# A change to a kernel

A Trainium2 kernel in Tile. Each change is traced through the code before it is run; then its result is given, and at the end why.

## The inputs

From the reference program:

~~~python
D_MODEL = 1024
BATCH = 1
SEQ = 1024
DEPTH = 2
MEM_LEN = 256
N_MIXERS = 4
GROUP_WIDTH = D_MODEL // N_MIXERS
HEAD_DIM = 64
GROUP_HEADS = GROUP_WIDTH // HEAD_DIM
Q_BLOCK = 128
RET_CHUNK = 128
RET_THETA = 10000.0
CONV_WIDTH = 4
LRU_C = 8.0
RWKV_W_RANK = 64
RWKV_A_RANK = 64
RWKV_V_RANK = 32
RWKV_G_RANK = 128
RWKV_GN_EPS = 64e-5
XATTN_HEADS = 4
XATTN_HEAD_DIM = D_MODEL // XATTN_HEADS
D_FF = 4 * D_MODEL
NORM_EPS = 1e-6
FOX_WIDTH = 3 * GROUP_WIDTH + GROUP_HEADS
LRU_WIDTH = 2 * GROUP_WIDTH
RWKV_WIDTH = 3 * GROUP_WIDTH + RWKV_W_RANK + RWKV_A_RANK + RWKV_G_RANK
RET_WIDTH = 4 * GROUP_WIDTH
FOX_OFF = 0
LRU_OFF = FOX_OFF + FOX_WIDTH
RWKV_OFF = LRU_OFF + LRU_WIDTH
RET_OFF = RWKV_OFF + RWKV_WIDTH
IN_WIDTH = RET_OFF + RET_WIDTH
kernel_name = 'hybrid_parallel_heads_decoder'
F32 = jnp.float32
~~~

The reference program's inputs, by name, type and shape:

~~~text
x: float32 [1, 1024, 1024]
mem: float32 [1, 256, 1024]
norm_mix_pre: float32 [2, 1024]
norm_mix_post: float32 [2, 1024]
norm_xa_pre: float32 [2, 1024]
norm_xa_post: float32 [2, 1024]
norm_mem: float32 [2, 1024]
norm_mlp_pre: float32 [2, 1024]
norm_mlp_post: float32 [2, 1024]
w_in: float32 [2, 1024, 3332]
w_out: float32 [2, 1024, 1024]
fox_f_bias: float32 [2, 4]
lru_conv_w: float32 [2, 4, 256]
lru_conv_b: float32 [2, 256]
lru_ra_w: float32 [2, 4, 64, 64]
lru_ra_b: float32 [2, 256]
lru_ri_w: float32 [2, 4, 64, 64]
lru_ri_b: float32 [2, 256]
lru_lambda: float32 [2, 256]
rwkv_mu: float32 [2, 1024]
rwkv_w0: float32 [2, 256]
rwkv_w2: float32 [2, 64, 256]
rwkv_a0: float32 [2, 256]
rwkv_a2: float32 [2, 64, 256]
rwkv_g2: float32 [2, 128, 256]
rwkv_k_k: float32 [2, 256]
rwkv_k_a: float32 [2, 256]
rwkv_r_k: float32 [2, 4, 64]
rwkv_gn_w: float32 [2, 256]
rwkv_gn_b: float32 [2, 256]
rwkv_v0: float32 [1, 256]
rwkv_v1: float32 [1, 256, 32]
rwkv_v2: float32 [1, 32, 256]
ret_gn_w: float32 [2, 256]
xa_wq: float32 [2, 1024, 1024]
xa_wk: float32 [2, 1024, 1024]
xa_wv: float32 [2, 1024, 1024]
xa_wo: float32 [2, 1024, 1024]
mlp_w1: float32 [2, 1024, 4096]
mlp_w2: float32 [2, 4096, 1024]
~~~

## The kernel

This version passes the check below. Parts that the changes do not touch are left out, as marked.

~~~python
from contextlib import ExitStack
import concourse.bass as bass
import concourse.tile as tile
from concourse import mybir
F32 = mybir.dt.float32
F32R = mybir.dt.float32r
BF16 = mybir.dt.bfloat16
AF = mybir.ActivationFunctionType
ALU = mybir.AluOpType
AX = mybir.AxisListType
PSUM = bass.MemoryType.PSUM
DRAM = bass.MemoryType.DRAM
D = 1024
S = 1024
MEM = 256
L = 2
G = 256
FF = 4096
EPS = 1e-6
GN_EPS = 64e-5
NT = S // 128
PP = {}
XN = 2
LAG = 2
N0, N1, LRU_N, RET0 = 3, 3, 3, 20
def _pp_layout():
    off = 0
    for name, n in (
        ("mu", 8), ("w0", 2), ("a0", 2), ("k_k", 2), ("k_a", 2), ("r_k", 2), ("v0", 2),
        ("conv_w", 8), ("conv_b", 2), ("ra_b", 2), ("ri_b", 2), ("lam", 2), ("ret_w", 2),
        ("gn_w", 4), ("gn_b", 4), ("f_b", 4),
    ):
        PP[name] = (off, n)
        off += n
    return off
NPP = _pp_layout()
def seq(*gens):
    for g in gens:
        yield from g
def alternate(*gens):
    gens = list(gens)
    while gens:
        gens = [g for g in gens if next(g, gens) is not gens]
        yield
class Kern:
    def __init__(self, ctx, tc, I, out):
        self.tc = tc
        self.nc = tc.nc
        self.I = I
        self.out = out
        pool = lambda name, **kw: ctx.enter_context(tc.tile_pool(name=name, **kw))
        self.cst = pool("cst", bufs=1)
        self.sm = pool("sm", bufs=2)
        self.big = pool("big", bufs=1)
        self.ps = pool("ps", bufs=1, space=PSUM)
        self.dr = pool("dr", bufs=1, space=DRAM)
        self.n = 0
        self.regctx = None
        self.nb = {"h": 16, "r": 16, "wr": 2, "wh": 5, "wl": 5, "x": 2, "xs": 2, "g": 2}
        self.npb = {"d": 2, "u": 4, "r": 2}
    def nm(self, s):
        self.n += 1
        return f"{s}_{self.n}"
    def open_region(self, name):
        if self.regctx is not None:
            self.regctx.close()
        self.regctx = ExitStack()
        self.reg = self.regctx.enter_context(self.tc.tile_pool(name=self.nm("reg" + name), bufs=1, reuse_waits="tile"))
    def slot(self, tag, shape=(128, 1024), dtype=F32, name="t"):
        return (self.reg if tag == "r" else self.big).tile(list(shape), dtype, name=self.nm(name), tag=tag, bufs=self.nb[tag])
    def psum(self, tag, shape=(128, 512), name="p"):
        full = self.ps.tile([128, 512], F32, name=self.nm(name), tag="ps_" + tag, bufs=self.npb[tag])
        n = 1
        for s in shape[1:]:
            n *= s
        ap = full[0:shape[0], 0:n]
        if len(shape) == 3:
            ap = ap.rearrange("p (a b) -> p a b", a=shape[1])
        elif len(shape) == 4:
            ap = ap.rearrange("p (a b c) -> p a b c", a=shape[1], b=shape[2])
        return ap
    def small(self, shape, tag, bufs=2):
        return self.sm.tile(list(shape), F32, name=self.nm(tag), tag=tag, bufs=bufs)
    def dram(self, shape, name):
        return self.dr.tile(list(shape), F32, name=self.nm(name), tag=self.nm("d" + name))
    def dma(self, out, in_):
        return self.nc.sync.dma_start(out, in_)
    def consts(self):
        nc = self.nc
        self.ident = self.cst.tile([128, 128], F32, name="ident")
        self.dma(self.ident, self.I["ident"])
        self.identb = self.cst.tile([128, 128], BF16, name="identb")
        nc.vector.tensor_copy(self.identb, self.ident)
        cm = self.slot("xs", (128, 128), name="cm")
        self.dma(cm, self.I["cmask"])
        self.cmaskb = self.cst.tile([128, 128], BF16, name="cmaskb")
        nc.vector.tensor_copy(self.cmaskb, cm)
        self.neghalf = self.cst.tile([128, 16], F32, name="neghalf")
        nc.vector.memset(self.neghalf, -0.5)
        self.pp = self.cst.tile([128, L, NPP], F32, name="pp")
        self.dma(self.pp, self.I["pp"].rearrange("l p n -> p l n"))
        self.pd = self.cst.tile([128, L, 24], F32, name="pd")
        pp, pd = self.pp, self.pd
        def col(name):
            o, n = PP[name]
            return pp[:, :, o:o + n]
        for i, name in enumerate(("w0", "a0", "v0", "ra_b", "ri_b", "ret_w")):
            nc.vector.tensor_scalar(pd[:, :, 2 * i:2 * i + 2], col(name), 0.5, None, ALU.mult)
        nc.vector.tensor_scalar(pd[:, :, 12:14], col("k_a"), -1.0, 1.0, ALU.mult, ALU.add)
        nc.vector.tensor_scalar(pd[:, :, 16:24], col("mu"), -1.0, 1.0, ALU.mult, ALU.add)
        lam = col("lam")
        t = self.small([128, L, 2], "lam0", 1)
        nc.scalar.activation(t, lam, AF.Abs)
        nc.scalar.activation(t, t, AF.Exp, scale=-1.0)
        nc.scalar.activation(t, t, AF.Ln, bias=1.0)
        m = self.small([128, L, 2], "lam1", 1)
        nc.vector.tensor_scalar(m, lam, 0.0, None, ALU.min)
        nc.vector.tensor_tensor(m, m, t, ALU.subtract)
        nc.vector.tensor_scalar(pd[:, :, 14:16], m, -2.0, None, ALU.mult)
    def par(self, l, name, i, rows=slice(0, 128)):
        o, n = PP[name]
        return self.pp[rows, l, o + i:o + i + 1]
    def half(self, l, name, i):
        o = 2 * ("w0", "a0", "v0", "ra_b", "ri_b", "ret_w").index(name)
        return self.pd[:, l, o + i:o + i + 1]
    def split(self, h, lo, src):
        self.nc.scalar.copy(h, src)
        self.nc.vector.tensor_tensor(lo, src, h, ALU.subtract)
    def wunit(self, src, n=1024, tags=("wh", "wl")):
        raw = self.slot("wr", name="wraw")
        self.dma(raw[:, 0:n], src)
        h = self.slot(tags[0], dtype=F32R, name="wh")
        lo = self.slot(tags[1], dtype=F32R, name="wl")
        self.split(h[:, 0:n], lo[:, 0:n], raw[:, 0:n])
        return h, lo
    def mm3(self, ps, wh, wl, xh, xl, first, last):
        mm = self.nc.tensor.matmul
        mm(ps, wh, xl, start=first, stop=False)
        mm(ps, wh, xh, start=False, stop=False)
        mm(ps, wl, xh, start=False, stop=last)
    def dense_fm_y(self, units, hT, evac, ahead=3):
        units = list(units)
        ws = [self.wunit(u) for _, u in units[0:ahead]]
        for i, (m, _) in enumerate(units):
            if i + ahead < len(units):
                ws.append(self.wunit(units[i + ahead][1]))
            wh, wl = (w.rearrange("p (k c) -> p k c", k=8) for w in ws[i])
            for half in (0, 1):
                ps = self.psum("d")
                for k in range(8):
                    xh, xl = hT[half][k // 2]
                    self.mm3(ps, wh[:, k], wl[:, k], xh[:, k % 2], xl[:, k % 2], k == 0, k == 7)
                    if k < 7:
                        yield
                evac(m, half, ps)
                yield
    def mm3m(self, ps, xh, xl, wh, wl, first, last):
        mm = self.nc.tensor.matmul
        mm(ps, xl, wh, start=first, stop=False)
        mm(ps, xh, wh, start=False, stop=False)
        mm(ps, xh, wl, start=False, stop=last)
    def dense_fm(self, units, hT, evac, group=4, halves=(0, 1), ws=None):
        units = list(units)
        for g0 in range(0, len(units), group):
            if ws is None or g0:
                ws = [self.wunit(u) for _, u in units[g0:g0 + group]]
            for half in halves:
                for j, (m, _) in enumerate(units[g0:g0 + group]):
                    wh, wl = (w.rearrange("p (k c) -> p k c", k=8) for w in ws[j])
                    ps = self.psum("d")
                    for k in range(8):
                        xh, xl = hT[half][k // 2]
                        self.mm3(ps, wh[:, k], wl[:, k], xh[:, k % 2], xl[:, k % 2], k == 0, k == 7)
                    evac(m, half, ps)
        return ws
    def rstd(self, ss, n, eps, k=1, ph=""):
        nc = self.nc
        t = self.small([128, max(k, 1)], "rs0" + ph, 3)
        nc.gpsimd.tensor_scalar(t[:, 0:k], ss, 1.0 / n, eps, ALU.mult, ALU.add)
        r = self.small([128, max(k, 1)], "rs1" + ph, 3)
        nc.gpsimd.tensor_tensor(r[:, 0:k], t[:, 0:k], self.neghalf[:, 0:k], ALU.pow)
        return r[:, 0:k]
    def gain(self, l, i):
        g = self.slot("g", name="gain")
        self.dma(g, self.I["gains"][l, i:i + 1, :].partition_broadcast(128))
        return g
    def new_hT(self, tag):
        r = []
        for half in range(2):
            r.append([
                tuple(self.slot(tag, (128, 2, 512), F32R, name="hT") for _ in range(2))
                for _ in range(4)
            ])
        return r
    def hT_half(self, tag):
        return [
            tuple(self.slot(tag, (128, 2, 512), F32R, name="hT") for _ in range(2))
            for _ in range(4)
        ]
    def scaled(self, x, g):
        nc = self.nc
        xs = self.slot("xs", name="xsn")
        ss = self.small([128, 1], "ssn", 3)
        nc.scalar.activation(xs, x, AF.Square, accum_out=ss)
        r = self.rstd(ss, D, EPS)
        nc.vector.scalar_tensor_tensor(xs, x, r, g, ALU.mult, ALU.mult)
        return xs
    def turn(self, xs, dst, c0, pst="u"):
        nc = self.nc
        for b in range(2):
            pt = self.psum(pst, (128, 4, 128), "pt")
            for j in range(4):
                k = 4 * b + j
                nc.tensor.transpose(pt[:, j, :], xs[:, k * 128:(k + 1) * 128], self.ident)
            for j in range(2):
                h, lo = dst(2 * b + j)
                self.split(h[:, :, c0:c0 + 128], lo[:, :, c0:c0 + 128], pt[:, 2 * j:2 * j + 2, :])
    def pre_norm(self, x, g, dst, c0):
        self.turn(self.scaled(x, g), dst, c0)
    def post_norm(self, ya, yb, x, g, pst="u"):
        nc = self.nc
        V = nc.vector
        ss = self.small([128, 2], "ssp", 3)
        jk = self.psum(pst, name="junk")
        nc.scalar.activation(jk, ya, AF.Square, accum_out=ss[:, 0:1])
        nc.scalar.activation(jk, yb, AF.Square, accum_out=ss[:, 1:2])
        s1 = self.small([128, 1], "ssq", 3)
        nc.gpsimd.tensor_tensor(s1, ss[:, 0:1], ss[:, 1:2], ALU.add)
        r = self.rstd(s1, D, EPS)
        for y, sl in ((ya, slice(0, 512)), (yb, slice(512, 1024))):
            V.tensor_tensor(y, y, g[:, sl], ALU.mult)
            V.scalar_tensor_tensor(x[:, sl], y, r, x[:, sl], ALU.mult, ALU.add)
    def turn_late(self, late, dst, tag, pst="u"):
        xs, tt = late.pop(0)
        half, c0 = tt // 4, (tt % 4) * 128
        if tt % 4 == 0:
            dst[half] = self.hT_half(tag)
        self.turn(xs, lambda kp: dst[half][kp], c0, pst)
    def load_x(self, xd, tt):
        x = self.slot("x", name="x")
        self.dma(x, xd[tt])
        return x
    def out_proj(self, w, src, gpost, gpre, xin, xout, tw, tag):
        ws = [[], []]
        def weights(n):
            for kp in range(4):
                u = self.wunit(w[n, kp], tags=("wh", "wl") if n == 0 else (tw, tw))
                ws[n].append(tuple(t.rearrange("p (k c) -> p k c", k=2) for t in u))
        weights(0)
        gp = gn = None
        dst, late = [None, None], []
        for half in range(2):
            ops, y0 = [], []
            for n in range(2):
                for j in range(4):
                    tt = 4 * half + j
                    if n == 0:
                        raw = self.slot("wr", (128, 8, 128), name="mraw")
                        for i in range(4):
                            self.dma(raw[:, 2 * i:2 * i + 2],
                                     src[i][:, :, 128 * tt:128 * tt + 128].rearrange("a p t -> p a t"))
                        mh, ml = (self.slot(tw, (128, 8, 128), F32R, name="mt") for _ in range(2))
                        self.split(mh, ml, raw)
                        ops.append((mh, ml))
                    elif ws[1] == []:
                        weights(1)
                        gp = self.gain(*gpost)
                        gn = self.gain(*gpre)
                    mh, ml = ops[j]
                    ps = self.psum("d" if n else "u")
                    for k in range(8):
                        wh, wl = ws[n][k // 2]
                        self.mm3m(ps, mh[:, k], ml[:, k], wh[:, k % 2], wl[:, k % 2], k == 0, k == 7)
                    if n == 0:
                        y0.append(ps)
                    else:
                        x = self.load_x(xin, tt)
                        self.post_norm(y0[j], ps, x, gp, "r")
                        self.dma(xout[tt], x)
                        late.append((self.scaled(x, gn), tt))
                    if len(late) > 2 or late and n == 0:
                        self.turn_late(late, dst, tag, "r")
        while late:
            self.turn_late(late, dst, tag, "r")
        return dst
    def first_norm(self):
        gn = self.gain(0, 0)
        xin = self.xd[0]
        dst = [None, None]
        for tt in range(NT):
            half, c0 = tt // 4, (tt % 4) * 128
            if tt % 4 == 0:
                dst[half] = self.hT_half("h")
            x = self.load_x(xin, tt)
            self.pre_norm(x, gn, lambda kp: dst[half][kp], c0)
        return dst
    def spill(self, dst, half, ps, st, scale=1.0):
        nc = self.nc
        if half == 0:
            st[0] = self.slot("xs", name="spl")
        nc.scalar.activation(st[0][:, 512 * half:512 * half + 512], ps, AF.Copy, scale=scale)
        if half == 1:
            self.dma(dst, st[0])
    def w_in_fm(self, l, units, hT, dsts, scale=1.0):
        nc = self.nc
        W = self.I["w_fm"]
        def evac(m, half, ps):
            st = self.slot("xs", (128, 512), name="spl")
            nc.scalar.activation(st, ps, AF.Copy, scale=scale)
            self.dma(dsts[m][:, 512 * half:512 * half + 512], st)
        yield from self.dense_fm_y([(i, W[l, m]) for i, m in enumerate(units)], hT, evac)
    def w_in_tm(self, hT, w, dst):
        nc = self.nc
        ws = [self.wunit(w[kp]) for kp in range(4)]
        ws = [tuple(t.rearrange("p (k c) -> p k c", k=2) for t in u) for u in ws]
        for tt in range(NT):
            half, c0 = tt // 4, (tt % 4) * 128
            ps = self.psum("d")
            for k in range(8):
                xh, xl = hT[half][k // 2]
                wh, wl = ws[k // 2]
                self.mm3m(ps, xh[:, k % 2, c0:c0 + 128], xl[:, k % 2, c0:c0 + 128], wh[:, k % 2], wl[:, k % 2],
                          k == 0, k == 7)
                if k < 7:
                    yield
            st = self.slot("xs", (128, 512), name="spt")
            nc.scalar.copy(st, ps)
            self.dma(dst[tt], st)
            yield
    def w_in_vf(self, l, hT, dst):
        nc = self.nc
        W = self.I["w_vf"]
# ... lines 333 to 337 left out
        for tt in range(NT):
            half, c0 = tt // 4, (tt % 4) * 128
            ps = self.psum("d", (128, 260))
            for k in range(8):
                xh, xl = hT[half][k // 2]
                wh, wl = ws[k]
                self.mm3m(ps, xh[:, k % 2, c0:c0 + 128], xl[:, k % 2, c0:c0 + 128], wh, wl, k == 0, k == 7)
                if k % 2:
                    yield
            st = self.slot("xs", (128, 260), name="spt")
            nc.scalar.copy(st, ps)
            self.dma(dst[tt], st)
            yield
    def q(self, shape=(128, 2, 256), name="rq", dtype=F32):
        return self.reg.tile(list(shape), dtype, name=self.nm(name), tag="q", bufs=32)
    def rwkv_setup(self, l, proj, vout, vfirst, mixd):
        st = dict(l=l, proj=proj, vout=vout, vfirst=vfirst, mixd=mixd)
        halo = self.small([128, 8, 1], f"halo{l}", 1)
        self.nc.vector.memset(halo, 0.0)
        M = self.small([128, 2, 64], "M", 2)
# ... lines 358 to 372 left out
    def rwkv_prep(self, st, qr, o):
        nc = self.nc
        V, A, P, T = nc.vector, nc.scalar, nc.gpsimd, nc.tensor
# ... lines 376 to 380 left out
        R = self.q
        BON = st["bon"]
# ... lines 383 to 415 left out
        A.activation(c2(cum), c2(cum), AF.Exp, scale=-1.0)
# ... lines 417 to 465 left out
        AR = [R((128, 4, 2, 64), name="AR") for _ in range(2)]
        BK = [R((128, 4, 2, 64), name="BK") for _ in range(2)]
# ... lines 468 to 500 left out
        X = [R((128, 4, 128), name="X") for _ in range(2)]
# ... lines 502 to 540 left out
    def rwkv_solve(self, st, o):
        nc = self.nc
        V, A, P, T = nc.vector, nc.scalar, nc.gpsimd, nc.tensor
        R = self.q
        Aa, td, qr = o["Aa"], o["td"], o["qr"]
        B = R((32, 2, 16, 16), name="Tb")
# ... lines 547 to 549 left out
        W = [R((128, 2, 2, 2, 64), name="W") for _ in range(2)]
# ... lines 551 to 608 left out
        flat = lambda ap: ap.rearrange("p a b -> p (a b)")
# ... lines 610 to 649 left out
    def rwkv_chain(self, st, o):
        nc = self.nc
        V, A, P, T = nc.vector, nc.scalar, nc.gpsimd, nc.tensor
        AR, Ar, X, Rs, W, AkV, pend = (o[n] for n in ("AR", "Ar", "X", "Rs", "W", "AkV", "pend"))
        M = st["M"]
        heads = [(ct, h, slice(64 * h, 64 * h + 64)) for ct in range(2) for h in range(2)]
        for c in range(4):
# ... lines 657 to 660 left out
            MP = self.small([128, 2, 64], "MP", 1)
            P.tensor_tensor(MP, M, pend[:, :, c:c + 1].to_broadcast([128, 2, 64]), ALU.mult)
            Z = self.small([128, 2, 64], "Z", 2)
# ... lines 664 to 682 left out
            M = st["M"] = Mn
            yield
    def rwkv_out(self, st, o):
        nc = self.nc
        V, A, P, T = nc.vector, nc.scalar, nc.gpsimd, nc.tensor
        l, qr = st["l"], o["qr"]
        c2 = lambda ap: ap.rearrange("p a b -> p (a b)")
        Y = o["AkV"]
# ... lines 691 to 716 left out
    def lru(self, l, proj, mixd):
        nc = self.nc
        V, A, P, T = nc.vector, nc.scalar, nc.gpsimd, nc.tensor
# ... lines 720 to 774 left out
    def ret(self, l, tmq, tmv, mixd):
        nc = self.nc
        V, A, P, T = nc.vector, nc.scalar, nc.gpsimd, nc.tensor
        H = lambda shape=(128, 512), name="re": self.q(shape, name)
# ... lines 779 to 877 left out
    def fox_gates(self, l, vfd):
        nc = self.nc
        V, A, P, T = nc.vector, nc.scalar, nc.gpsimd, nc.tensor
# ... lines 881 to 883 left out
        o, _ = PP["f_b"]
# ... lines 885 to 887 left out
        A.activation(e, e, AF.Exp, scale=-1.0)
        A.activation(e, e, AF.Ln, bias=1.0)
# ... lines 890 to 907 left out
    def fox(self, l, qkd, vfd, cd, mixd):
        nc = self.nc
        V, A, P, T = nc.vector, nc.scalar, nc.gpsimd, nc.tensor
        n = [0]
        def H(shape=(128, 1024), dtype=F32, name="fo"):
            n[0] += 1
            return self.slot("xgxg"[n[0] - 16] if 16 <= n[0] < 20 else "h", shape, dtype, name=name)
# ... lines 915 to 946 left out
        def row_max(h, b):
# ... lines 948 to 967 left out
            for j in range(4):
                T.transpose(pm[:, 128 * j:128 * j + 128], mc[:, j:j + 1], self.ident)
            bs = slice(512 * b, 512 * b + 512)
            A.copy(q2[96:97, bs], pm)
            V.tensor_tensor(q2[64:65, bs], pm, q2[96:97, bs], ALU.subtract)
            yield
        def values(ct, b):
            ot = self.q((128, 4, 2, 64), name="fot")
            for hh in range(2):
                h = 2 * ct + hh
                q1, q2, k1, k2 = qk[h]
                pT = []
                for kt in range(4 * b + 4):
                    pT.append(self.q((128, 512), name="fpt"))
                    q0 = max(0, 128 * kt - 512 * b)
                    ps = self.psum("u", (128, 512))
                    diag = kt >= 4 * b
                    ks, qs = slice(128 * kt, 128 * kt + 128), slice(512 * b + q0, 512 * b + 512)
                    T.matmul(ps[:, q0:512], k1[:, ks], q1[:, qs], start=True, stop=False)
                    T.matmul(ps[:, q0:512], k2[0:97, ks], q2[0:97, qs], start=False, stop=not diag)
                    if diag:
                        T.matmul(ps[:, q0:q0 + 128], self.cmaskb, self.identb, start=False, stop=True)
                    A.activation(pT[-1][:, q0:512], ps[:, q0:512], AF.Exp)
                    yield
                po = self.psum("u", (128, 4, 65))
                for j in range(4):
                    last = 4 * b + j
                    for kt in range(last + 1):
                        if kt % 4 == 3:
                            yield
                        T.matmul(po[:, j], pT[kt][:, 128 * j:128 * j + 128], vt[kt // 3][:, kt % 3, h],
                                 start=kt == 0, stop=kt == last)
                ri = self.small([128, 4, 1], "fri", 2)
                V.reciprocal(ri, po[:, :, 64:65])
                V.tensor_tensor(ot[:, :, hh], po[:, :, 0:64], ri.to_broadcast([128, 4, 64]), ALU.mult)
            py = self.psum("u", (128, 4, 128))
            for j in range(4):
                T.transpose(py[:, j], ot[:, j].rearrange("p a b -> p (a b)"), self.ident)
            ost = self.q((128, 512), name="fost")
            A.copy(ost, py.rearrange("p a b -> p (a b)"))
            self.dma(mixd[0][ct][:, 512 * b:512 * b + 512], ost)
        qk = [None] * 4
        for h in (0, 1):
            yield from load(h)
        yield "kv"
        for h in (2, 3):
            yield from load(h)
        rm = [[row_max(h, b) for b in range(2)] for h in range(4)]
        yield from seq(*rm[0], *rm[1])
        yield from alternate(seq(values(0, 0), values(0, 1)), seq(*rm[2], *rm[3]))
        yield from seq(values(1, 0), values(1, 1))
    def mem_kv(self, l, kd, vd):
        nc = self.nc
        V, A, P, T = nc.vector, nc.scalar, nc.gpsimd, nc.tensor
        gm = self.slot("xs", name="gain")
        self.dma(gm, self.I["gains"][l, 6:7, :].partition_broadcast(128))
        mT = [tuple(self.slot(tag, (128, 4, 256), F32R, name="mT") for tag in "xg") for _ in range(2)]
        for mt in range(2):
            x = self.slot("wr", name="mem")
            self.dma(x, self.I["mem"][128 * mt:128 * mt + 128])
            self.pre_norm(x, gm, lambda kp: tuple(t[:, 2 * (kp % 2):2 * (kp % 2) + 2, :] for t in mT[kp // 2]),
                          128 * mt)
        yield
        ws = [self.wunit(self.I["xa_wk"][l, m]) for m in range(3)]
        for m in range(8):
            if m + 3 < 8:
                ws.append(self.wunit(self.I["xa_wk"][l, m + 3]))
            wh, wl = (w.rearrange("p (k c) -> p k c", k=8) for w in ws[m])
            ps = self.psum("d", (128, 256))
            for k in range(8):
                xh, xl = mT[k // 4]
                self.mm3(ps, wh[:, k], wl[:, k], xh[:, k % 4], xl[:, k % 4], k == 0, k == 7)
                if k % 2:
                    yield
            st = self.slot("xs", (128, 256), name="kst")
            A.copy(st, ps)
            self.dma(kd[m // 4][:, m % 4], st)
        for n in range(2):
            ws = [self.wunit(self.I["xa_wv"][l, n, kp]) for kp in range(4)]
            ws = [tuple(t.rearrange("p (k c) -> p k c", k=2) for t in u) for u in ws]
            for mt in range(2):
                ps = self.psum("d")
                for k in range(8):
                    xh, xl = mT[k // 4]
                    wh, wl = ws[k // 2]
                    sl = slice(128 * mt, 128 * mt + 128)
                    self.mm3m(ps, xh[:, k % 4, sl], xl[:, k % 4, sl], wh[:, k % 2], wl[:, k % 2], k == 0, k == 7)
                    yield
                st = self.slot("xs", (128, 512), name="vst")
                A.copy(st, ps)
                self.dma(vd[mt][:, 512 * n:512 * n + 512], st)
    def xattn(self, l, hT, kv, od):
        nc = self.nc
        V, A, P, T = nc.vector, nc.scalar, nc.gpsimd, nc.tensor
        q = [None] * 4
        def evac(m, half, ps):
            h = m // 2
            if q[h] is None:
                q[h] = [[self.slot("h", (128, 2, 512), F32R, name="xq") for _ in range(2)] for _ in range(2)]
            qh, ql = (t[:, m % 2] for t in q[h][half])
            A.activation(qh, ps, AF.Copy, scale=1.0 / 16)
            V.scalar_tensor_tensor(ql, ps, 1.0 / 16, qh, ALU.mult, ALU.subtract)
        def memory(h):
            raw = self.slot("wr", (128, 2, 2, 256), name="kvraw")
            self.dma(raw[:, 0], kv[0][h // 2][:, 2 * (h % 2):2 * (h % 2) + 2])
            for mt in range(2):
                self.dma(raw[:, 1, mt], kv[1][mt][:, 256 * h:256 * h + 256])
            m = [self.slot("h", (128, 2, 2, 256), F32R, name="kvm") for _ in range(2)]
            self.split(m[0], m[1], raw)
            return m
        def attend(h, half, m):
            mh, ml = m
            qh, ql = q[h][half]
            ph, pl = (self.slot("h", (128, 2, 512), F32R, name="xpT") for _ in range(2))
            for tp in range(2):
                ps = self.psum("u", (128, 2, 256))
                for j in range(2):
                    sl = slice(128 * (2 * tp + j), 128 * (2 * tp + j) + 128)
                    for i in range(2):
                        self.mm3m(ps[:, j], qh[:, i, sl], ql[:, i, sl], mh[:, 0, i], ml[:, 0, i], i == 0, i == 1)
                mx = self.small([128, 2], "xmx", 3)
                V.tensor_reduce(mx, ps, AX.X, ALU.max, negate=True)
                p = self.slot("g", (128, 2, 256), name="xp")
                sm = self.small([128, 2], "xsm", 3)
                for j in range(2):
                    A.activation(p[:, j], ps[:, j], AF.Exp, bias=mx[:, j:j + 1], accum_out=sm[:, j:j + 1])
                ri = self.small([128, 2], "xri", 3)
                V.reciprocal(ri, sm)
                for j in range(2):
                    P.tensor_scalar(p[:, j], p[:, j], ri[:, j:j + 1], None, ALU.mult)
                yield
                pt = self.psum("u", (128, 2, 2, 128))
                for j in range(2):
                    for mt in range(2):
                        T.transpose(pt[:, mt, j], p[:, j, 128 * mt:128 * mt + 128], self.ident)
                sl = slice(256 * tp, 256 * tp + 256)
                flat = pt.rearrange("p m j t -> p m (j t)")
                self.split(ph[:, :, sl], pl[:, :, sl], flat)
                yield
            for j in range(2):
                ps = self.psum("r")
                for mt in range(2):
                    c = slice(128 * j, 128 * j + 128)
                    self.mm3(ps, mh[:, 1, mt, c], ml[:, 1, mt, c], ph[:, mt], pl[:, mt], mt == 0, mt == 1)
                st = self.slot("xs", (128, 512), name="xo")
                A.copy(st, ps)
                self.dma(od[h][j][:, 512 * half:512 * half + 512], st)
                yield
        units = [(m, self.I["xa_wq"][l, m]) for m in range(8)]
        wq = self.dense_fm_y(units, hT, evac)
        for _ in range(32):
            next(wq)
        for h in range(4):
            m = memory(h)
            for i, _ in enumerate(seq(attend(h, 0, m), attend(h, 1, m))):
                for _ in range(XN):
                    next(wq, None)
            if h < 3:
                for _ in range(32 - 12 * XN):
                    next(wq)
    def mlp(self, l, hT, gpost, gpre, xin, xout, last):
        nc = self.nc
        V, A, P, T = nc.vector, nc.scalar, nc.gpsimd, nc.tensor
        acc = [self.slot("r", name="acc") for _ in range(NT)]
        nblk = FF // 512
        dst, late = [None, None], []
        for b in range(nblk):
            hid = [None] * 4
            def evac(m, half, ps):
                if half == 0:
                    hid[m] = tuple(self.slot("r", dtype=F32R, name="hid") for _ in range(2))
                hh, ll = hid[m]
                sl = slice(512 * half, 512 * half + 512)
                t = self.slot("xs", (128, 2, 512), name="hr")
                A.activation(t[:, 0], ps, AF.Relu)
                V.scalar_tensor_tensor(t[:, 1], ps, 0.0, t[:, 0], ALU.max, ALU.mult)
                self.split(hh[:, sl], ll[:, sl], t[:, 1])
            self.dense_fm([(m, self.I["mlp_w1"][l, 4 * b + m]) for m in range(4)], hT, evac)
            ws = [self.wunit(self.I["mlp_w2"][l, 4 * b + m]) for m in range(4)]
            if b == nblk - 1:
                gp = self.gain(*gpost)
                gn = None if last else self.gain(*gpre)
            for tt in range(NT):
                half, c0 = tt // 4, (tt % 4) * 128
                for n in range(2):
                    ps = self.psum("d")
                    cs = slice(512 * n, 512 * n + 512)
                    for m in range(4):
                        hh, ll = hid[m]
                        wh, wl = ws[m]
                        sl = slice(128 * tt, 128 * tt + 128)
                        self.mm3m(ps, hh[:, sl], ll[:, sl], wh[:, cs], wl[:, cs], m == 0, m == 3)
                    if b == 0:
                        A.copy(acc[tt][:, cs], ps)
                    else:
                        V.tensor_tensor(acc[tt][:, cs], ps, acc[tt][:, cs], ALU.add)
                if b == nblk - 1:
                    x = self.load_x(xin, tt)
                    self.post_norm(acc[tt][:, 0:512], acc[tt][:, 512:1024], x, gp)
                    self.dma(xout[tt], x)
                    if not last:
                        late.append((self.scaled(x, gn), tt))
                        if tt >= LAG:
                            self.turn_late(late, dst, "h")
        while late:
            self.turn_late(late, dst, "h")
        return dst
    def run(self, nl=L, upto=99):
        I = self.I
# ... lines 1177 to 1180 left out
        self.open_region("k")
        hT = self.first_norm()
        vfirst = None
        for l in range(nl):
            hT = self.layer(l, hT, vfirst)
            vfirst = self.vout
        self.regctx.close()
    def layer(self, l, hT, vfirst):
        I = self.I
        last = l == L - 1
        pj = [self.dram([128, S], "pj") for _ in range(16)]
        mixd = [self.dram([2, 128, S], "mx") for _ in range(4)]
        tq = [self.dram([128, 512], "tq") for _ in range(NT)]
        tv = [self.dram([128, 512], "tv") for _ in range(NT)]
# ... lines 1195 to 1197 left out
        self.open_region("m")
        def weave(chains, fill, n):
            chains = [c for c in chains]
            while chains:
                chains = [c for c in chains if next(c, self) is not self]
                for _ in range(n):
                    next(fill, None)
        def dense():
            yield from self.w_in_fm(l, range(12, 16), hT, pj[12:16])
            lru = self.lru(l, pj[12:16], mixd)
            for g in (self.w_in_fm(l, range(8, 10), hT, pj[8:10], 0.125), self.w_in_fm(l, range(10, 12), hT, pj[10:12]),
                      self.w_in_vf(l, hT, vf)):
                for i, _ in enumerate(g):
                    if i % LRU_N == 0:
                        next(lru, None)
                    yield
            for _ in lru:
                yield
            cd = self.fox_gates(l, vf)
            mem = self.mem_kv(l, *kv)
            next(mem)
            yield
            yield from self.w_in_tm(hT, I["w_ret"][l, 1], tv)
            for i, _ in enumerate(self.w_in_tm(hT, I["w_ret"][l, 0], tq)):
                tm[0] = i
                yield
            for x in self.fox(l, pj[8:12], vf, cd, mixd):
                yield
                if x == "kv":
                    yield from mem
        def ret():
            while tm[0] < RET0:
                yield
            yield from self.ret(l, tq, tv, mixd)
        tm = [0]
        kv = [self.dram([128, 4, 256], "kd") for _ in range(2)], [self.dram([128, D], "vd") for _ in range(2)]
        order = (6, 7, 2, 3, 0, 1, 4, 5)
        first = self.w_in_fm(l, order, hT, [pj[m] for m in order])
        for i in range(16 * 5):
            next(first)
        st = self.rwkv_setup(l, pj, vout, vfirst, mixd)
        fill = seq(first, dense())
        oq = [{} for _ in range(4)]
        weave([seq(self.rwkv_prep(st, 0, oq[0]), self.rwkv_solve(st, oq[0]))], fill, N0)
        for i in range(4):
            ch = [seq(self.rwkv_chain(st, oq[i]), self.rwkv_out(st, oq[i]))]
            if i < 3:
                ch.append(seq(self.rwkv_prep(st, i + 1, oq[i + 1]), self.rwkv_solve(st, oq[i + 1])))
            else:
                ch.append(ret())
            weave(ch, fill, N1)
        for _ in fill:
            pass
        self.open_region("a")
        x = self.xd[3 * l:3 * l + 4]
        od = [self.dram([2, 128, S], "xo") for _ in range(4)]
        hT = self.out_proj(I["w_out"][l], mixd, (l, 1), (l, 2), x[0], x[1], "h", "r")
        self.xattn(l, hT, kv, od)
        hT = self.out_proj(I["xa_wo"][l], od, (l, 3), (l, 4), x[1], x[2], "r", "h")
        return self.mlp(l, hT, (l, 5), None if last else (l + 1, 0), x[2], x[3], last)
def _host(inp):
    import numpy as np
    f = np.float32
    g = {k: np.asarray(v) for k, v in inp.items()}
    A = {}
    A["x"] = np.ascontiguousarray(g["x"][0])
    A["mem"] = np.ascontiguousarray(g["mem"][0])
    A["gains"] = np.stack([g["norm_mix_pre"], g["norm_mix_post"], g["norm_xa_pre"], g["norm_xa_post"],
                           g["norm_mlp_pre"], g["norm_mlp_post"], g["norm_mem"]], axis=1)
    def stat(w):
        l, k, n = w.shape
        return np.ascontiguousarray(
            w.reshape(l, k // 128, 128, n // 128, 128).transpose(0, 3, 2, 1, 4)).reshape(l, n // 128, 128, k)
    def mov(w):
        l, k, n = w.shape
        return np.ascontiguousarray(
            w.reshape(l, k // 256, 2, 128, n // 512, 512).transpose(0, 4, 1, 3, 2, 5)
        ).reshape(l, n // 512, k // 256, 128, 1024)
    w = g["w_in"]
    F, LR, RW, RE = 0, 772, 1284, 2308
# ... lines 1278 to 1280 left out
    A["w_ret"] = mov(w[:, :, RE:RE + 1024])
    A["w_out"] = mov(g["w_out"])
    A["xa_wo"] = mov(g["xa_wo"])
    A["xa_wv"] = mov(g["xa_wv"])
    A["xa_wk"] = stat(g["xa_wk"])
# ... lines 1286 to 1295 left out
    lw = np.zeros((L, 128, 2, 2, 64), f)
    for i, nme in enumerate(("lru_ra_w", "lru_ri_w")):
        for h in range(4):
            ct, o = h // 2, 64 * (h % 2)
# ... lines 1300 to 1302 left out
    def put(name, v, l0=0):
        o, n = PP[name]
        v = np.asarray(v)
        pp[l0:, :, o:o + n] = v.reshape(v.shape[0], n, 128).transpose(0, 2, 1)
# ... lines 1307 to 1322 left out
    A["pp"] = pp
    A["ident"] = np.eye(128, dtype=f)
    i = np.arange(128)
    A["cmask"] = np.where(i[None, :] <= i[:, None], f(0), f(-1e30)).astype(f)
# ... lines 1327 to 1336 left out
    half = 32
# ... lines 1338 to 1349 left out
        ps = slice(64 * (h % 2), 64 * (h % 2) + 64)
# ... lines 1351 to 1355 left out
def kernel(**inputs):
    import numpy as np
    import concourse.bacc as bacc
    from concourse.bass_utils import run_bass_kernel_spmd
    arrays = _host(inputs)
    nc = bacc.Bacc("TRN2", target_bir_lowering=False, num_devices=1)
    aps = {k: nc.dram_tensor("in_" + k, v.shape, F32, kind="ExternalInput").ap() for k, v in arrays.items()}
    out = nc.dram_tensor("out", (S, D), F32, kind="ExternalOutput").ap()
    with tile.TileContext(nc) as tc, ExitStack() as ctx:
        Kern(ctx, tc, aps, out).run()
    r = run_bass_kernel_spmd(nc, [{"in_" + k: v for k, v in arrays.items()}], core_ids=[0])
    return np.asarray(r.results[0]["out"]).reshape(1, S, D)
~~~

## The check

Each version is built for the chip and then run in the instruction-level simulator with its race detector on. The run must end, and the outputs must be finite and agree with the reference within bounds. A version can fail by a data race, a semaphore race, a deadlock, NaN or inf, wrong values, a read of memory that it has not written, or a refusal by the build. The simulator fills memory that was never written with NaN and refuses most reads of bytes that still belong to an earlier tile. Tile gives a tile its slot at its first write; tiles of one tag take their slots in the order in which the code first writes them, while other ready work may be reordered; a deadlock over slots is found when the kernel is built. The race detector takes semaphore waits and drains, with what follows from them, as order. Queue order serves between TensorE's matmuls and transposes, except in the row-tile case below; on another engine it does not order a compute instruction's write after an earlier compute instruction's read, whatever the distance. It also counts as data races, when nothing orders them, two engines on one PSUM bank and 32-partition quadrant, reads included; two matmuls from different row tiles of one tiling mode into one bank and quadrant; and two Pool instructions in which different Q7 cores both read or both write the same 16 partitions, the cores being counted from each operand's start partition. A wait on an engine's compute instruction covers its earlier compute instructions. Most reads of SBUF or PSUM bytes last written under another tensor's name are refused, padding included.

## Change 1, to the kernel above

~~~diff
--- before.py
+++ after.py
@@ -20,7 +20,6 @@
 GN_EPS = 64e-5
 NT = S // 128
 PP = {}
-XN = 2
 LAG = 2
 N0, N1, LRU_N, RET0 = 3, 3, 3, 20
 def _pp_layout():
@@ -138,22 +137,22 @@
         mm(ps, wh, xl, start=first, stop=False)
         mm(ps, wh, xh, start=False, stop=False)
         mm(ps, wl, xh, start=False, stop=last)
-    def dense_fm_y(self, units, hT, evac, ahead=3):
+    def dense_fm_y(self, units, hT, evac, ahead=3, paired=0):
         units = list(units)
+        n = len(units) - paired
         ws = [self.wunit(u) for _, u in units[0:ahead]]
-        for i, (m, _) in enumerate(units):
-            if i + ahead < len(units):
+        for i, half in [(i, h) for i in range(n) for h in (0, 1)] + [(i, h) for h in (0, 1) for i in range(n, n + paired)]:
+            if half == 0 and i + ahead < len(units):
                 ws.append(self.wunit(units[i + ahead][1]))
             wh, wl = (w.rearrange("p (k c) -> p k c", k=8) for w in ws[i])
-            for half in (0, 1):
-                ps = self.psum("d")
-                for k in range(8):
-                    xh, xl = hT[half][k // 2]
-                    self.mm3(ps, wh[:, k], wl[:, k], xh[:, k % 2], xl[:, k % 2], k == 0, k == 7)
-                    if k < 7:
-                        yield
-                evac(m, half, ps)
-                yield
+            ps = self.psum("d")
+            for k in range(8):
+                xh, xl = hT[half][k // 2]
+                self.mm3(ps, wh[:, k], wl[:, k], xh[:, k % 2], xl[:, k % 2], k == 0, k == 7)
+                if k < 7:
+                    yield
+            evac(units[i][0], half, ps)
+            yield
     def mm3m(self, ps, xh, xl, wh, wl, first, last):
         mm = self.nc.tensor.matmul
         mm(ps, xl, wh, start=first, stop=False)
@@ -240,7 +239,7 @@
         x = self.slot("x", name="x")
         self.dma(x, xd[tt])
         return x
-    def out_proj(self, w, src, gpost, gpre, xin, xout, tw, tag):
+    def out_proj(self, w, src, gpost, gpre, xin, xout, tw, tag, dst):
         ws = [[], []]
         def weights(n):
             for kp in range(4):
@@ -248,7 +247,7 @@
                 ws[n].append(tuple(t.rearrange("p (k c) -> p k c", k=2) for t in u))
         weights(0)
         gp = gn = None
-        dst, late = [None, None], []
+        late = []
         for half in range(2):
             ops, y0 = [], []
             for n in range(2):
@@ -271,6 +270,8 @@
                     for k in range(8):
                         wh, wl = ws[n][k // 2]
                         self.mm3m(ps, mh[:, k], ml[:, k], wh[:, k % 2], wl[:, k % 2], k == 0, k == 7)
+                        if k < 7:
+                            yield
                     if n == 0:
                         y0.append(ps)
                     else:
@@ -280,9 +281,9 @@
                         late.append((self.scaled(x, gn), tt))
                     if len(late) > 2 or late and n == 0:
                         self.turn_late(late, dst, tag, "r")
+                    yield
         while late:
             self.turn_late(late, dst, tag, "r")
-        return dst
     def first_norm(self):
         gn = self.gain(0, 0)
         xin = self.xd[0]
@@ -1056,7 +1057,7 @@
                 st = self.slot("xs", (128, 512), name="vst")
                 A.copy(st, ps)
                 self.dma(vd[mt][:, 512 * n:512 * n + 512], st)
-    def xattn(self, l, hT, kv, od):
+    def xattn(self, l, hT, kv, od, after):
         nc = self.nc
         V, A, P, T = nc.vector, nc.scalar, nc.gpsimd, nc.tensor
         q = [None] * 4
@@ -1075,56 +1076,70 @@
             m = [self.slot("h", (128, 2, 2, 256), F32R, name="kvm") for _ in range(2)]
             self.split(m[0], m[1], raw)
             return m
-        def attend(h, half, m):
-            mh, ml = m
+        def scores(h, half, tp, m):
             qh, ql = q[h][half]
-            ph, pl = (self.slot("h", (128, 2, 512), F32R, name="xpT") for _ in range(2))
-            for tp in range(2):
-                ps = self.psum("u", (128, 2, 256))
-                for j in range(2):
-                    sl = slice(128 * (2 * tp + j), 128 * (2 * tp + j) + 128)
-                    for i in range(2):
-                        self.mm3m(ps[:, j], qh[:, i, sl], ql[:, i, sl], mh[:, 0, i], ml[:, 0, i], i == 0, i == 1)
-                mx = self.small([128, 2], "xmx", 3)
-                V.tensor_reduce(mx, ps, AX.X, ALU.max, negate=True)
-                p = self.slot("g", (128, 2, 256), name="xp")
-                sm = self.small([128, 2], "xsm", 3)
-                for j in range(2):
-                    A.activation(p[:, j], ps[:, j], AF.Exp, bias=mx[:, j:j + 1], accum_out=sm[:, j:j + 1])
-                ri = self.small([128, 2], "xri", 3)
-                V.reciprocal(ri, sm)
-                for j in range(2):
-                    P.tensor_scalar(p[:, j], p[:, j], ri[:, j:j + 1], None, ALU.mult)
-                yield
-                pt = self.psum("u", (128, 2, 2, 128))
-                for j in range(2):
-                    for mt in range(2):
-                        T.transpose(pt[:, mt, j], p[:, j, 128 * mt:128 * mt + 128], self.ident)
-                sl = slice(256 * tp, 256 * tp + 256)
-                flat = pt.rearrange("p m j t -> p m (j t)")
-                self.split(ph[:, :, sl], pl[:, :, sl], flat)
-                yield
+            ps = self.psum("u", (128, 2, 256))
+            for j in range(2):
+                sl = slice(128 * (2 * tp + j), 128 * (2 * tp + j) + 128)
+                for i in range(2):
+                    self.mm3m(ps[:, j], qh[:, i, sl], ql[:, i, sl], m[0][:, 0, i], m[1][:, 0, i], i == 0, i == 1)
+            mx = self.small([128, 2], "xmx", 3)
+            V.tensor_reduce(mx, ps, AX.X, ALU.max, negate=True)
+            p = self.slot("g", (128, 2, 256), name="xp")
+            sm = self.small([128, 2], "xsm", 3)
+            for j in range(2):
+                A.activation(p[:, j], ps[:, j], AF.Exp, bias=mx[:, j:j + 1], accum_out=sm[:, j:j + 1])
+            ri = self.small([128, 2], "xri", 3)
+            V.reciprocal(ri, sm)
+            for j in range(2):
+                P.tensor_scalar(p[:, j], p[:, j], ri[:, j:j + 1], None, ALU.mult)
+            return p
+        def turn(tp, p, ph, pl):
+            pt = self.psum("u", (128, 2, 2, 128))
+            for j in range(2):
+                for mt in range(2):
+                    T.transpose(pt[:, mt, j], p[:, j, 128 * mt:128 * mt + 128], self.ident)
+            sl = slice(256 * tp, 256 * tp + 256)
+            self.split(ph[:, :, sl], pl[:, :, sl], pt.rearrange("p m j t -> p m (j t)"))
+        def values(h, half, m, ph, pl):
             for j in range(2):
                 ps = self.psum("r")
+                c = slice(128 * j, 128 * j + 128)
                 for mt in range(2):
-                    c = slice(128 * j, 128 * j + 128)
-                    self.mm3(ps, mh[:, 1, mt, c], ml[:, 1, mt, c], ph[:, mt], pl[:, mt], mt == 0, mt == 1)
+                    self.mm3(ps, m[0][:, 1, mt, c], m[1][:, 1, mt, c], ph[:, mt], pl[:, mt], mt == 0, mt == 1)
                 st = self.slot("xs", (128, 512), name="xo")
                 A.copy(st, ps)
                 self.dma(od[h][j][:, 512 * half:512 * half + 512], st)
-                yield
         units = [(m, self.I["xa_wq"][l, m]) for m in range(8)]
-        wq = self.dense_fm_y(units, hT, evac)
+        fill = self.dense_fm_y(units, hT, evac, paired=2)
         for _ in range(32):
-            next(wq)
-        for h in range(4):
-            m = memory(h)
-            for i, _ in enumerate(seq(attend(h, 0, m), attend(h, 1, m))):
-                for _ in range(XN):
-                    next(wq, None)
-            if h < 3:
-                for _ in range(32 - 12 * XN):
-                    next(wq)
+            next(fill)
+        m = [memory(0)] + [None] * 3
+        steps = [(h, half, tp) for h in range(4) for half in range(2) for tp in range(2)]
+        p, pT = {}, {}
+        for k in range(len(steps) + 2):
+            if k == 15:
+                for _ in fill:
+                    pass
+                fill = after
+            n = 8 if k < 8 or k >= 12 else 4
+            if k < len(steps):
+                h, half, tp = steps[k]
+                p[k] = scores(h, half, tp, m[h])
+                if k % 4 == 1 and h < 3:
+                    m[h + 1] = memory(h + 1)
+            for _ in range(n // 2):
+                next(fill, None)
+            if 1 <= k <= len(steps):
+                h, half, tp = steps[k - 1]
+                if tp == 0:
+                    pT[h, half] = [self.slot("h", (128, 2, 512), F32R, name="xpT") for _ in range(2)]
+                turn(tp, p.pop(k - 1), *pT[h, half])
+            if k >= 2 and steps[k - 2][2] == 1:
+                h, half, tp = steps[k - 2]
+                values(h, half, m[h], *pT.pop((h, half)))
+            for _ in range(n - n // 2):
+                next(fill, None)
     def mlp(self, l, hT, gpost, gpre, xin, xout, last):
         nc = self.nc
         V, A, P, T = nc.vector, nc.scalar, nc.gpsimd, nc.tensor
@@ -1251,9 +1266,15 @@
         self.open_region("a")
         x = self.xd[3 * l:3 * l + 4]
         od = [self.dram([2, 128, S], "xo") for _ in range(4)]
-        hT = self.out_proj(I["w_out"][l], mixd, (l, 1), (l, 2), x[0], x[1], "h", "r")
-        self.xattn(l, hT, kv, od)
-        hT = self.out_proj(I["xa_wo"][l], od, (l, 3), (l, 4), x[1], x[2], "r", "h")
+        hT = [None, None]
+        for _ in self.out_proj(I["w_out"][l], mixd, (l, 1), (l, 2), x[0], x[1], "h", "r", hT):
+            pass
+        hO = [None, None]
+        after = self.out_proj(I["xa_wo"][l], od, (l, 3), (l, 4), x[1], x[2], "r", "h", hO)
+        self.xattn(l, hT, kv, od, after)
+        for _ in after:
+            pass
+        hT = hO
         return self.mlp(l, hT, (l, 5), None if last else (l + 1, 0), x[2], x[3], last)
 def _host(inp):
     import numpy as np
~~~

### Trace

1. Hunks in diff order.
   - The constant `XN` goes.
   - `dense_fm_y` gains `paired`: the last `paired` units run half 0 for all of them, then half 1. It touches tags wr, wh, wl and PSUM `d`.
   - `out_proj` becomes a generator with `dst` passed in: seven yields inside each k loop and one per token tile for each n. Besides `small` tiles, it touches tags wh, wl, wr, `tw`, `tag`, g, xs, x and PSUM `u`, `d`, `r`.
   - `xattn` gains `after`. `attend` is split into `scores`, `turn` and `values`, driven by an 18-trip software pipeline. Besides `small` tiles and what `dense_fm_y` and `after` take, it touches tags h, g, wr, xs and PSUM `u`, `r`.
   - `layer` builds `after` from the second `out_proj`, hands it to `xattn`, and drains what remains.

2. Leftover names: is `XN` still used? Its only uses were in the removed loops of `xattn`. The new local `turn(tp, p, ph, pl)` does not collide with the method, since `turn_late` calls `self.turn`. Closed.

3. `dense_fm_y` with `paired=0` gives (i,0),(i,1) for each i, with the prefetch at `half == 0`, so the other callers keep their order. With 8 units and `paired=2`, n = 6 and the tail is (6,0),(7,0),(6,1),(7,1). At i = 4 half 0 the prefetch reaches unit 7. Four wh slots of five are then live (4 to 7), so the build sees no slot cycle.

4. Yields of the query projection: 8 per (unit, half), 128 in all. The initial 32 finish units 0 and 1, which is q[0]. Trips 0 to 7 take 8 each: head 1 ends with trip 3, head 2 with trip 7. Trips 8 to 11 take 4 each, 16 in all, so (6,0) and (7,0) are complete before `scores` of k = 12. Trips 12 and 13 take 16 more, so (6,1) and (7,1) are complete before k = 14. Each evac is emitted before the eighth yield of its group. Every `scores` therefore follows the write of its q operand.

5. Tag h (16 slots), by hand.
   - After the start: q[0] 4 and m[0] 2, so 6.
   - k = 0 adds q[1] half 0, giving 8. k = 1 adds m[1], pT[0,0] and q[1] half 1, giving 14.
   - k = 3: q[0] half 0 had its last reader at k = 1, so pT[0,1] fits. `values(0,0)` then ends pT[0,0].
   - Later heads repeat with earlier tiles ending: q[h] half by half, m[h] at the second `values` of its head.

   Each needed slot is released by readers already emitted. No cycle here.

6. Tag g (2 slots): `scores(k)` writes p[k] while p[k-1] is live, and `turn` of k-1 ends it within the same trip. Two are enough. The gains of `after` arrive only at n = 1, after `xattn` has ended.

7. PSUM `u` (4 slots): the n = 0 results of `after` stay in `y0`. `after` is advanced 4 + 4 times in trip 15, 8 in trip 16 and 8 in trip 17, that is 24 steps or three token tiles. `turn` in trip 15 sees one held slot, and in trip 16 two. `values` uses `r`. At least one `u` slot is always free, so this closes.

8. Tag r (16 slots): the old hT fills all 16. At k = 15, `for _ in fill: pass` emits any remaining readers before `after` writes its first `mt`, so those slots can be released. Closed.

9. Data read by `after`: is every `od[h]` written before its first read? The readers are `self.dma(raw[:, 2 * i:2 * i + 2], src[i][:, :, 128 * tt:128 * tt + 128]...)` for i = 0 to 3, with `src = od`. The writers are `self.dma(od[h][j][:, 512 * half:512 * half + 512], st)` in `values`.
   - Step index is 4h + 2·half + tp. `values(h, half)` is emitted at k = index + 2 with tp = 1.
   - `values(2,1)` belongs to index 11 and is emitted in trip 13. od[0] to od[2] are thus complete.
   - `values(3,0)` belongs to index 13 and is emitted in trip 15.
   - `values(3,1)` belongs to index 15 and is emitted in trip 17.

10. Order inside trip 15. First `fill = after`. Then `scores(3,1,1)`. Then `for _ in range(n // 2): next(fill, None)` with n = 8, so four advances. Then `turn` of step 14. Only after that does `values(h, half, m[h], ...)` run for steps[13] = (3,0). The first of the four advances runs `weights(0)`, allocates `mraw` for tt = 0, and issues all four loads, i = 3 included, before it meets its first yield after k = 0 of the matmul loop.

11. Does anything else write od[3] beforehand? `od = [self.dram([2, 128, S], "xo") for _ in range(4)]` makes a fresh tile with a tag of its own in each layer, and the only printed writer is `values`. The load of `od[3][:, :, 0:128]` (two row blocks of 128 × 128 fp32) therefore comes before any write of that tile. Tile takes dependencies from the order in which the code accesses a tile, so it can only make the later store wait for this load. It cannot make the load wait for the store. The DMA fetches DRAM that no instruction has written, NaN in the simulator, and the tile has not had its first write. This holds on every schedule.

12. Other token tiles: tt = 1 starts on the ninth advance, the first of trip 16, after `values(3,0)`, so tiles 1 to 3 see written bytes. Half 1 is read only when `for _ in after` drains in `layer`, after trip 17 wrote (3,1). The fault is confined to token tile 0 and head 3.

13. In `layer`, the first `out_proj` is drained fully before `xattn`. hT is filled in place through `dst[half] = self.hT_half(tag)`, and hO likewise before `mlp`. Those close.

14. Weighing. The slot and PSUM counts close, and the query timing closes. One certain fault remains: trip 15 advances `after` before `values(3,0)` has stored od[3] half 0, so its first token tile loads unwritten DRAM in layer 0 already. NaN would follow downstream, but the unwritten read is met first. The forecast is a read of memory never written.

Verdict before the run: it reads memory that it has not written, or goes out of bounds (chance of passing: 3 in 100).

### Result

The version produced NaN or inf.

~~~text
NonfiniteError: xo_1332_6479 has 32768 nan elements, 100%
~~~

## Trying a fix

Steps 9 to 11 found it: `xo_1332_6479` fits `od[3]`, and the 32768 NaN elements are 2 × 128 × 128, its token tile 0 load. `values(3, 0)` must precede trip 15's first `next(fill, None)`; its inputs are complete in trip 14, so moving it keeps the overlap.

~~~diff
--- before.py
+++ after.py
@@ -1129,4 +1129,7 @@
                 if k % 4 == 1 and h < 3:
                     m[h + 1] = memory(h + 1)
+            if k >= 2 and steps[k - 2][2] == 1:
+                h, half, tp = steps[k - 2]
+                values(h, half, m[h], *pT.pop((h, half)))
             for _ in range(n // 2):
                 next(fill, None)
@@ -1136,7 +1139,4 @@
                     pT[h, half] = [self.slot("h", (128, 2, 512), F32R, name="xpT") for _ in range(2)]
                 turn(tp, p.pop(k - 1), *pT[h, half])
-            if k >= 2 and steps[k - 2][2] == 1:
-                h, half, tp = steps[k - 2]
-                values(h, half, m[h], *pT.pop((h, half)))
             for _ in range(n - n // 2):
                 next(fill, None)
~~~

In trip 15 both half 0 stores of `od[3]` now precede the first load of `after`, so Tile orders that load behind them. The three tiles begun in `xattn` read only half 0. `values` still follows its `turn` by one trip, and its `h` tiles end earlier. PSUM `u` holds at most two results of `after` beside the last `turn`. A slot cycle or a race hidden by the NaN is the remaining, modest risk. Chance of passing: 88 in 100.

The patched version passed the check.

The pass confirms that emitting `values` ahead of the first `next(fill, None)` orders the `od[3]` store before its load, and that no race lay behind the NaN. A slot cycle could not have been hidden by the NaN, as the try supposed: a deadlock over slots is found at the build, and change 1 had been built before it ran. Only the moved `values` could have made a new one, and the pass excludes that. The patch cures the fault and keeps the 24 advances of `after`. It gives up half a trip of filler between `turn` and `values` in all trips where `values` runs. The patched version was not run on a chip.

## Why change 1 failed

The deciding rule is the code's own order. Tile derives dependencies from the order in which the code accesses a tile, so it can make a later store wait for an earlier load but not the reverse. Before the change, `xattn` ran to its end before the second `out_proj` was called, and that call order protected the loads. A chip would be harmed too (not run): it would load whatever that DRAM held as head 3's output.

The trace in hindsight. The forecast named the true cause but not the kind of failure: it expected the run to stop at a read of memory never written, and the run reported NaN in the tile. Steps 9 to 11 decided it, and they hold: the trip of `values(3,0)`, the four advances ahead of it, and the lack of any other writer or helpful wait. The query yields (128 in all, used up by trip 13) and the 24 advances of `after` recount correctly.

The message settles the unwritten read, and its count fits tt = 0. That the run got as far as the simulator also bears out the conclusion of steps 5 to 8 that the slots form no cycle, since a deadlock over slots would have stopped the build. The patched version still advances `after` 24 times inside `xattn`, and its pass bears out the same conclusion with `values` half a trip earlier. No deciding step rested on left-out lines.

To carry over. When a consumer generator is woven into its producer's software pipeline, find for each load of the consumer the trip, and the position within that trip, where the store of the bytes it reads is emitted, and check that the advance which issues the load comes after it. The first advance issues every load before the first yield. Stores whose bytes only later advances read may come later.
